# A change to a kernel

A Trainium2 kernel in Tile for eight cores. Each change is traced through the code before it is run; then its result is given, and at the end why.

## The reference

~~~python
import jax, jax.numpy as jnp
from jax import lax
import numpy as np
D_MODEL = 1024
BATCH = 1
SEQ = 2048
DEPTH = 1
MIX_W = D_MODEL
POOL_W = MIX_W // 2
POOL_GROUPS = 4
POOL_GC = POOL_W // POOL_GROUPS
POOL_WINDOWS = (2, 4, 8, 16)
RWKV_C = MIX_W - POOL_W
HEAD_N = 64
N_HEAD = RWKV_C // HEAD_N
DECAY_LORA = 64
ICLR_LORA = 64
GATE_LORA = 128
SHIFT_COLS = 3 * RWKV_C + DECAY_LORA + ICLR_LORA + GATE_LORA
IN_COLS = POOL_W + SHIFT_COLS
D_FF = ((8 * D_MODEL // 3 + 255) // 256) * 256
RMS_EPS = 1e-6
GN_EPS = 64e-5
kernel_name = "hybrid_pool_rwkv7_adaln_block"
def _rmsnorm(x, g):
    xf = x.astype(jnp.float32)
    y = xf * lax.rsqrt(jnp.mean(xf * xf, axis=-1, keepdims=True) + RMS_EPS)
    return (y * g.astype(jnp.float32)).astype(x.dtype)
def _modulate(h, shift, scale):
    return h * (1.0 + scale[:, None, :]) + shift[:, None, :]
def _token_shift(z):
    return jnp.pad(z, ((0, 0), (1, 0), (0, 0)))[:, :-1]
def _pool_mixer(u, pool_w, pool_scale):
    B, T, _ = u.shape
    uf = u.astype(jnp.float32).reshape(B, T, POOL_GROUPS, POOL_GC)
    cs = jnp.cumsum(uf, axis=1)
    t = jnp.arange(T)
    pooled = []
    for gi, w in enumerate(POOL_WINDOWS):
        csg = cs[:, :, gi]
        prev = jnp.pad(csg, ((0, 0), (w, 0), (0, 0)))[:, :T]
        cnt = jnp.minimum(t + 1, w).astype(jnp.float32)[None, :, None]
        pooled.append((csg - prev) / cnt)
    d = (jnp.stack(pooled, axis=2) - uf).astype(u.dtype)
    y = jnp.einsum('btgc,gcd->btgd', d, pool_w).reshape(B, T, POOL_W)
    return y * pool_scale
def _rwkv7_step(S, inp):
    r, w, k, v, a_vec, b_vec = inp
    sa = jnp.einsum('bhij,bhj->bhi', S, a_vec)
    S = S * w[:, :, None, :] + sa[..., None] * b_vec[:, :, None, :] + v[..., None] * k[:, :, None, :]
    y = jnp.einsum('bhij,bhj->bhi', S, r)
    return S, y
def _rwkv7_mixer(z, w0, w_decay_up, a0, w_iclr_up, w_gate_up, k_k, k_a, r_k, lnx_w, lnx_b):
    B, T, _ = z.shape
    f32 = jnp.float32
    cuts = np.cumsum([RWKV_C, RWKV_C, RWKV_C, DECAY_LORA, ICLR_LORA])
    r, k, v, xw, xa, xg = jnp.split(z, [int(i) for i in cuts], axis=-1)
    w_log = -jax.nn.softplus(-(w0 + jnp.tanh(xw) @ w_decay_up)) - 0.5
    decay = jnp.exp(-jnp.exp(w_log.astype(f32)))
    a = jax.nn.sigmoid(a0 + xa @ w_iclr_up)
    g = jax.nn.sigmoid(xg) @ w_gate_up
    heads = lambda t_: t_.astype(f32).reshape(B, T, N_HEAD, HEAD_N)
    kk = heads(k * k_k)
    kk = kk / jnp.maximum(jnp.sqrt(jnp.sum(kk * kk, axis=-1, keepdims=True)), 1e-12)
    k = k * (1.0 + (a - 1.0) * k_a)
    rh, kh, vh, wh, ah = heads(r), heads(k), heads(v), heads(decay), heads(a)
    tm = lambda t_: jnp.moveaxis(t_, 1, 0)
    S0 = jnp.zeros((B, N_HEAD, HEAD_N, HEAD_N), f32)
    _, y = lax.scan(_rwkv7_step, S0, (tm(rh), tm(wh), tm(kh), tm(vh), tm(-kk), tm(kk * ah)))
    y = jnp.moveaxis(y, 0, 1)
    mu = jnp.mean(y, axis=-1, keepdims=True)
    var = jnp.mean(jnp.square(y - mu), axis=-1, keepdims=True)
    yn = ((y - mu) * lax.rsqrt(var + GN_EPS)).reshape(B, T, RWKV_C) * lnx_w + lnx_b
    bonus = jnp.sum(rh * kh * r_k.astype(f32).reshape(N_HEAD, HEAD_N), axis=-1, keepdims=True) * vh
    out = (yn + bonus.reshape(B, T, RWKV_C)) * g
    return out.astype(z.dtype)
def setup_float32(seed: int = 0) -> dict:
    key = jax.random.key(0)
    ks = iter(jax.random.split(key, 32))
    f32 = jnp.float32
    nrm = lambda shape, s: jax.random.normal(next(ks), shape, f32) * s
    uni = lambda shape, lo, hi: jax.random.uniform(next(ks), shape, f32, lo, hi)
    L, D, C = DEPTH, D_MODEL, RWKV_C
    return {
        "x": nrm((BATCH, SEQ, D), 1.0),
        "c": nrm((BATCH, D), 1.0),
        "ada_w": nrm((L, D, 6 * D), D ** -0.5),
        "ada_b": nrm((L, 6 * D), 0.02),
        "norm1_g": 1.0 + nrm((L, D), 0.02),
        "w_in": nrm((L, D, IN_COLS), D ** -0.5),
        "mu_shift": uni((L, SHIFT_COLS), 0.05, 0.95),
        "pool_w": nrm((L, POOL_GROUPS, POOL_GC, POOL_GC), POOL_GC ** -0.5),
        "pool_scale": 1.0 + nrm((L, POOL_W), 0.1),
        "w0": uni((L, C), -6.0, -1.0),
        "w_decay_up": nrm((L, DECAY_LORA, C), 0.5 * DECAY_LORA ** -0.5),
        "a0": nrm((L, C), 0.1),
        "w_iclr_up": nrm((L, ICLR_LORA, C), 0.5 * ICLR_LORA ** -0.5),
        "w_gate_up": nrm((L, GATE_LORA, C), GATE_LORA ** -0.5),
        "k_k": 0.85 + nrm((L, C), 0.02),
        "k_a": 1.0 + nrm((L, C), 0.02),
        "r_k": nrm((L, C), 0.1),
        "lnx_w": 1.0 + nrm((L, C), 0.02),
        "lnx_b": nrm((L, C), 0.02),
        "w_out": nrm((L, MIX_W, D), MIX_W ** -0.5),
        "norm2_g": 1.0 + nrm((L, D), 0.02),
        "w_ffn_gu": nrm((L, D, 2 * D_FF), D ** -0.5),
        "w_ffn_down": nrm((L, D_FF, D), D_FF ** -0.5),
        "final_g": 1.0 + nrm((D,), 0.02),
    }
def reference_float32(x, c, ada_w, ada_b, norm1_g, w_in, mu_shift, pool_w, pool_scale, w0, w_decay_up, a0,
              w_iclr_up, w_gate_up, k_k, k_a, r_k, lnx_w, lnx_b, w_out, norm2_g, w_ffn_gu,
              w_ffn_down, final_g):
    c_act = jax.nn.silu(c)
    for i in range(DEPTH):
        mod = c_act @ ada_w[i] + ada_b[i]
        sh1, sc1, g1, sh2, sc2, g2 = jnp.split(mod, 6, axis=-1)
        h = _modulate(_rmsnorm(x, norm1_g[i]), sh1, sc1)
        z = h @ w_in[i]
        u_pool = z[..., :POOL_W]
        zr = z[..., POOL_W:]
        zr = zr + (_token_shift(zr) - zr) * mu_shift[i]
        y_pool = _pool_mixer(u_pool, pool_w[i], pool_scale[i])
        y_rwkv = _rwkv7_mixer(zr, w0[i], w_decay_up[i], a0[i], w_iclr_up[i], w_gate_up[i],
                              k_k[i], k_a[i], r_k[i], lnx_w[i], lnx_b[i])
        mix = jnp.concatenate([y_pool, y_rwkv], axis=-1) @ w_out[i]
        x = x + g1[:, None, :] * mix
        h2 = _modulate(_rmsnorm(x, norm2_g[i]), sh2, sc2)
        gate, up = jnp.split(h2 @ w_ffn_gu[i], 2, axis=-1)
        x = x + g2[:, None, :] * ((jax.nn.silu(gate) * up) @ w_ffn_down[i])
    return _rmsnorm(x, final_g)
_drawn_inputs = setup_float32
def setup_float32(seed=0):
    import zlib
    import numpy as np
    out = dict(_drawn_inputs(seed))
    spreads = {}
    factors = {'norm1_g': 4.846,
     'w_decay_up': 10.176,
     'a0': 5.698,
     'k_a': 3.525,
     'lnx_w': 200.0,
     'lnx_b': 200.0,
     'norm2_g': 20.513,
     'final_g': 24.374,
     'pool_scale': 6.029,
     'k_k': 64.0}
    for name, (base, spread) in spreads.items():
        noise = np.random.default_rng([zlib.crc32(name.encode()), seed]).standard_normal(out[name].shape)
        drawn = base * np.exp(spread * noise) if base else spread * noise
        out[name] = __import__('jax').numpy.asarray(drawn.astype(out[name].dtype))
    for name, factor in factors.items():
        out[name] = (out[name] * factor).astype(out[name].dtype)
    return out
def setup_inputs():
    return {k: jnp.asarray(v).astype(jnp.bfloat16) for k, v in setup_float32(0).items()}
def reference(**inputs):
    out = reference_float32(**{k: v.astype(jnp.float32) for k, v in inputs.items()})
    return jax.tree.map(lambda v: v.astype(jnp.bfloat16), out)
~~~

## The kernel

This version passes the check below.

~~~python
import ml_dtypes
import numpy as np
import concourse.bass as bass
import concourse.tile as tile
from concourse import mybir
from concourse.libnrt import PhysicalAddress, get_dma_mask_from_physical, logical_to_physical_core_id
BF = mybir.dt.bfloat16
F32 = mybir.dt.float32
AF = mybir.ActivationFunctionType
ALU = mybir.AluOpType
NCORE = 8
GROUPS = [list(range(NCORE))]
D = 1024
KD = 8
T = 2048
NT = T // NCORE
HALO = 16
NX = NT + HALO
POOL_W = 512
RC = 512
NP = 4
NCH = NT // 64
NU = NP * NCH
FF = 2816
NF = FF // 128
FA = 2
FB = 16
WINDOWS = (2, 4, 8, 16)
LAM = float(np.exp(-0.5))
RMS_EPS = 1e-6
GN_EPS = 64e-5
def input_shard_spec():
    return {}
def _bf(a):
    return np.ascontiguousarray(np.asarray(a, np.float32).astype(ml_dtypes.bfloat16))
def _constants():
    ident = np.eye(128)
    blk = np.kron(np.eye(2), np.ones((64, 64)))
    ones = np.ones((128, 128))
    ci = np.concatenate([np.eye(64) - 1.0 / 64] * 2, axis=0)
    r = np.arange(64)
    strict = (r[:, None] < r[None, :]).astype(np.float32)
    incl = (r[:, None] <= r[None, :]).astype(np.float32)
    low = (r[:, None] > r[None, :]).astype(np.float32)
    m = np.concatenate([-0.5 * strict, -0.5 * incl, strict, incl, -0.5 * low], axis=1)
    mask = np.concatenate([m, m], axis=0)
    reset = np.ones((128, NT))
    reset[:, ::64] = 0.0
    eye2 = np.concatenate([np.eye(64)] * 2, axis=0)
    sel = np.kron(np.eye(2), np.ones((64, 1)))
    return _bf(np.concatenate([ident, ones, ci, mask, reset, eye2, sel, blk], axis=1))
def _percore():
    tab = np.zeros((NCORE, 80), np.float32)
    for c in range(NCORE):
        tab[c, 0] = 1.0 if c > 0 else 0.0
        for q in range(7):
            tab[c, 1 + q] = 1.0 if q < c else 0.0
            tab[c, 65 + q] = 0.0 if q < c else 1.0
    return tab
def _poolfix():
    tab = np.zeros((NCORE, 64), np.float32)
    for c in range(NCORE):
        for g, w in enumerate(WINDOWS):
            for t in range(16):
                tab[c, g * 16 + t] = 1.0 / min(c * NT + t + 1, w)
    return tab
def kernel(tc, ins, outs):
    nc = tc.nc
    out = outs[0]
    pid = nc.partition_id()
    V, S, P, G, Q = nc.vector, nc.scalar, nc.tensor, nc.gpsimd, nc.sync
    cst_np = _constants()
    NCST = cst_np.shape[1]
    cst_d = nc.inline_tensor(cst_np, name="cst")
    core_d = nc.inline_tensor(_percore(), name="pcore")
    pfix_d = nc.inline_tensor(_poolfix(), name="pfix")
    x = ins["x"][0]
    ada_w = ins["ada_w"][0]
    w_in = ins["w_in"][0]
    from contextlib import ExitStack
    ctx = ExitStack()
    with ctx:
        cp = ctx.enter_context(tc.sbuf_pool(name="cp", bufs=1))
        ps = ctx.enter_context(tc.psum_pool(name="ps", bufs=1))
        gup = ExitStack()
        wgp = gup.enter_context(tc.sbuf_pool(name="wgp", bufs=1, side="right"))
        def psum(tag, shape, dt=F32):
            return ps.tile(shape, dt, name=tag, tag=tag, bufs={"a": 3, "b": 5}[tag])
        def ct(shape, dt, name):
            return cp.tile(shape, dt, name=name)
        cst = ct([128, NCST], BF, "cst")
        off = [0]
        def cut(n):
            off[0] += n
            return cst[:, off[0] - n:off[0]]
        ident, ones, ci, mask, reset, eye2, sel, blk = cut(128), cut(128), cut(64), cut(320), cut(NT), cut(64), cut(2), cut(128)
        pcore = ct([128, 80], F32, "pcore")
        pfix = ct([128, 64], F32, "pfix")
        par = ct([128, 80], F32, "par")
        xT = ct([128, KD, NT], BF, "xT")
        mixT = ct([128, KD, NT], BF, "mixT")
        gm1 = ct([128, 8], F32, "gm1")
        sh1 = ct([128, 8], F32, "sh1")
        m2 = ct([128, NCORE, 4], F32, "m2")
        m2s = ct([128, 4], F32, "m2s")
        two = ct([1, 1], BF, "two")
        g2b = ct([128, D], BF, "g2b")
        gm2 = ct([128, 8], F32, "gm2")
        mh = ct([128, 1], F32, "mh")
        w_out = wgp.tile([128, KD, D], BF, name="w_out")
        guA = wgp.tile([128, KD, 2, FA * 128], BF, name="guA")
        zctx = ExitStack()
        zp = zctx.enter_context(tc.sbuf_pool(name="zp", bufs=1))
        def zt(shape, dt, name, bufs=1):
            return zp.tile(shape, dt, name=name, tag=name, bufs=bufs)
        zwctx = ExitStack()
        zwp = zwctx.enter_context(tc.sbuf_pool(name="zw", bufs=1, side="right"))
        def zw(shape, dt, name, bufs=1):
            return zwp.tile(shape, dt, name=name, tag=name, bufs=bufs)
        win = zw([128, KD, POOL_W + 3 * RC + 256], BF, "win")
        sxctx = ExitStack()
        sxp = sxctx.enter_context(tc.sbuf_pool(name="sx", bufs=1, side="right"))
        def sx(shape, dt, name, bufs=1):
            return sxp.tile(shape, dt, name=name, tag=name, bufs=bufs)
        LC = POOL_W + 3 * RC
        xr = sx([128, 2, D], BF, "xr")
        xh = sx([HALO, D], BF, "xh")
        ada = sx([128, KD, 6, 128], BF, "ada")
        stc = sx([8, 128], BF, "stc")
        stg = sx([128, 128], BF, "stg")
        adab = sx([1, 6, 128], BF, "adab")
        adar = ada_w.rearrange("(k p) n -> p k n", p=128)
        winr = w_in.rearrange("(k p) n -> p k n", p=128)
        hb = ((pid + 7) % 8) * NT + (NT - HALO)
        S.dma_start(out=stc[:], in_=ins["c"].rearrange("a (n p) -> (a n) p", p=128))
        S.dma_start(out=cst[:, 0:128], in_=cst_d[:, 0:128])
        for j in (0, 1):
            Q.dma_start(out=ada[:, :, j, :], in_=adar[:, :, bass.ds(pid * 128 + j * D, 128)])
        Q.dma_start(out=xh[:], in_=x[bass.ds(hb, HALO), :])
        Q.dma_start(out=xr[:], in_=x[bass.ds(pid * NT, NT), :].rearrange("(b p) d -> p b d", p=128))
        G.dma_start(out=adab[:], in_=ins["ada_b"].rearrange("a (j n) -> a j n", j=6)[:, :, bass.ds(pid * 128, 128)])
        G.dma_start(out=pcore[:], in_=core_d[bass.ds(pid, 1), :].broadcast_to([128, 80]))
        Q.dma_start(out=cst[:, 128:], in_=cst_d[:, 128:])
        cact = zt([128, 8], BF, "cact")
        cth = zt([128, 8], F32, "cth")
        ptc = psum("b", [128, 8], BF)
        P.transpose(ptc[:], stc[:], ident[0:8, 0:8])
        S.activation(cth[:], ptc[:], AF.Tanh, scale=0.5)
        V.scalar_tensor_tensor(cact[:], cth[:], 1.0, ptc[:], ALU.add, ALU.mult)
        row = 0
        prow = {}
        for i, (nm, n) in enumerate((("norm1_g", 8), ("mu_shift", 14), ("w0", 4), ("a0", 4), ("k_k", 4), ("k_a", 4), ("r_k", 4),
                                     ("norm2_g", 8), ("pool_scale", 4), ("lnx_w", 4), ("lnx_b", 4))):
            prow[nm] = row
            (S if i % 2 else Q).dma_start(out=stg[row:row + n, :], in_=ins[nm].rearrange("a (n p) -> (a n) p", p=128))
            row += n
        npar = row
        wdec = zt([128, 2, RC], BF, "wdec")
        wgt = zt([128, RC], BF, "wgt")
        pw = zt([128, 4, 128], BF, "pw")
        V.memset(wdec[64:128, 0, :], 0.0)
        V.memset(wdec[0:64, 1, :], 0.0)
        G.dma_start(out=wdec[0:64, 0, :], in_=ins["w_decay_up"][0])
        G.dma_start(out=wdec[64:128, 1, :], in_=ins["w_iclr_up"][0])
        G.dma_start(out=wgt[:], in_=ins["w_gate_up"][0])
        G.dma_start(out=pfix[:], in_=pfix_d[bass.ds(pid, 1), :].broadcast_to([128, 64]))
        G.dma_start(out=pw[:], in_=ins["pool_w"][0].rearrange("g c d -> c g d"))
        Q.dma_start(out=win[:, :, LC:LC + 256], in_=winr[:, :, LC:LC + 256])
        for c0 in (2 * RC, RC, 3 * RC):
            Q.dma_start(out=win[:, :, c0:c0 + RC], in_=winr[:, :, c0:c0 + RC])
        for j in range(2, 6):
            Q.dma_start(out=ada[:, :, j, :], in_=adar[:, :, bass.ds(pid * 128 + j * D, 128)])
        Q.dma_start(out=win[:, :, 0:POOL_W], in_=winr[:, :, 0:POOL_W])
        gur = ins["w_ffn_gu"][0].rearrange("(k p) (o n) -> p k o n", p=128, o=2)
        def load_gu(dst, f0, f1):
            b = 0 if f0 < FA else FA if f0 < FB else FB
            for o in range(2):
                Q.dma_start(out=dst[:, :, o, (f0 - b) * 128:(f1 - b) * 128], in_=gur[:, :, o, f0 * 128:f1 * 128])
        Q.dma_start(out=w_out[:], in_=ins["w_out"][0].rearrange("(k p) n -> p k n", p=128))
        load_gu(guA, 0, FA)
        def evac(dst, src):
            nc.any.tensor_copy(dst, src)
        V.memset(mh[:], -0.5)
        V.memset(two[:], 2.0)
        def mod_local(j0, n, snd):
            pm = psum("b", [128, 8])
            for j in range(n):
                for k in range(KD):
                    P.matmul(pm[:, j:j + 1], lhsT=ada[:, k, j0 + j, :], rhs=cact[:, k:k + 1], start=(k == 0), stop=False)
                P.matmul(pm[:, j:j + 1], lhsT=adab[:, j0 + j, :], rhs=two[:], start=False, stop=True)
            V.tensor_scalar(snd, pm[:, 0:n], 0.5, None, ALU.mult)
        m1s = sx([128, 2], F32, "m1s")
        m1 = sx([128, NCORE, 2], F32, "m1")
        mod_local(0, 2, m1s[:])
        sq = sx([128, D], BF, "sq", 2)
        sqb = sx([128, D], BF, "sq", 2)
        sst = sx([128, 4], F32, "sst")
        V.memset(sst[:, 2:3], 1.0)
        V.memset(sst[:, 3:4], 1.0)
        S.activation(sq[0:HALO], xh[:], AF.Square, accum_out=sst[0:HALO, 2:3])
        S.activation(sq[:], xr[:, 0], AF.Square, accum_out=sst[:, 0:1])
        V.tensor_tensor_reduce(sqb[:], xr[:, 1], xr[:, 1], 1.0, 0.0, ALU.mult, ALU.add, sst[:, 1:2])
        V.tensor_scalar(sst[:, 0:3], sst[:, 0:3], 1.0 / D, RMS_EPS, ALU.mult, ALU.add)
        with tc.collective(replica_groups=GROUPS, shared_outs=[m1[:]], sems=1) as cc:
            inc = cc.remote_dma_broadcast_einops(m1[:], m1s[:], remote_sem=cc.sems[0], repeat="R p f -> S p R f")
            cc.wait_inc(cc.sems[0], inc, acquire=[m1[:]])
        G.tensor_tensor(sst[:, 0:3], sst[:, 0:3], mh[:].broadcast_to([128, 3]), ALU.pow)
        for kk in range(0, KD, 2):
            pt = psum("b", [128, 2, NT], BF)
            for k in (kk, kk + 1):
                for b in range(2):
                    P.transpose(pt[:, k - kk, b * 128:b * 128 + 128], xr[:, b, k * 128:k * 128 + 128], ident)
            evac(xT[:, kk:kk + 2, :], pt[:])
        ptp = psum("b", [128, 128], BF)
        P.transpose(ptp[:, 0:npar], stg[0:npar, :], ident[0:npar, 0:npar])
        V.tensor_copy(par[:, 0:npar], ptp[:, 0:npar])
        def prm(nm, i):
            return par[:, prow[nm] + i:prow[nm] + i + 1]
        def prms(nm, n=4):
            return par[:, prow[nm]:prow[nm] + n]
        omm = ct([128, 14], F32, "omm")
        V.tensor_scalar(omm[:], prms("mu_shift", 14), -1.0, 1.0, ALU.mult, ALU.add)
        hw = ct([128, 2, 4], F32, "hw")
        V.tensor_scalar(hw[:, 0], prms("w0"), 0.5, None, ALU.mult)
        V.tensor_scalar(hw[:, 1], prms("a0"), 0.5, None, ALU.mult)
        hka = ct([128, 4], F32, "hka")
        oka = ct([128, 4], F32, "oka")
        V.tensor_scalar(hka[:], prms("k_a"), 0.5, None, ALU.mult)
        V.tensor_scalar(oka[:], prms("k_a"), -0.5, 1.0, ALU.mult, ALU.add)
        V.tensor_copy(sh1[:], m1[:, :, 0])
        V.scalar_tensor_tensor(gm1, m1[:, :, 1], 1.0, prms("norm1_g", 8), ALU.add, ALU.mult)
        dgr = sx([128, 3, 128], BF, "dgr")
        S.activation(dgr[:, 1], ident, AF.Copy, scale=sst[:, 1:2])
        for i in (2, 0):
            V.tensor_scalar(dgr[:, i], ident, sst[:, i:i + 1], None, ALU.mult)
        hT = zt([128, KD, NX], BF, "hT")
        for k in range(KD):
            px = psum("ab"[k % 2], [128, 512])
            P.matmul(px[:, 0:HALO], lhsT=xh[:, k * 128:k * 128 + 128], rhs=dgr[0:HALO, 2, 0:HALO], start=True, stop=True)
            for b in range(2):
                P.matmul(px[:, HALO + b * 128:HALO + b * 128 + 128], lhsT=xr[:, b, k * 128:k * 128 + 128], rhs=dgr[:, b], start=True, stop=True)
            if k % 2:
                S.activation(hT[:, k, :], px[:, 0:NX], AF.Identity, scale=gm1[:, k:k + 1], bias=sh1[:, k:k + 1])
            else:
                V.tensor_scalar(hT[:, k, :], px[:, 0:NX], gm1[:, k:k + 1], sh1[:, k:k + 1], ALU.mult, ALU.add)
        for k in (0, 4):
            V.tensor_scalar(hT[:, k:k + 4, 0:HALO], hT[:, k:k + 4, 0:HALO], pcore[:, 0:1], None, ALU.mult)
        def zcols(c0):
            pz = psum("a", [128, 512])
            for k in range(KD):
                P.matmul(pz[:, 0:NT + 1], lhsT=win[:, k, c0:c0 + 128], rhs=hT[:, k, HALO - 1:NX], start=(k == 0), stop=(k == KD - 1))
            return pz
        def shifted(c0, dst):
            i = (c0 - POOL_W) // 128
            pz = zcols(c0)
            t = zt([128, NT], F32, "zs", 2)
            S.activation(t[:], pz[:, 0:NT], AF.Copy, scale=prm("mu_shift", i))
            V.scalar_tensor_tensor(dst, pz[:, 1:NT + 1], omm[:, i:i + 1], t[:], ALU.mult, ALU.add)
        l1 = zt([128, NT], BF, "l1")
        l2 = zt([128, NT], BF, "l2")
        shifted(LC, l1[:])
        S.activation(l1[0:64, :], l1[0:64, :], AF.Tanh)
        H2 = (slice(0, 64), slice(64, 128))
        snd = zt([128, NP, 128], BF, "snd")
        QY, XG, GT, GW, GB = ([None] * NP for _ in range(5))
        late = []
        def ch(ap):
            return ap.rearrange("p (c t) -> p c t", t=64)
        def bc(ap, n=64):
            return ap.unsqueeze(2).broadcast_to([128, ap.shape[1], n])
        kTs, aTs, css, rnbs = [], [], [], []
        for q in range(NP):
            kT = zt([128, NT], BF, f"kT{q}")
            shifted(POOL_W + RC + q * 128, kT[:])
            ksq = zt([128, NT], BF, "ksq", 2)
            S.activation(ksq[:], kT[:], AF.Square, scale=prm("k_k", q))
            pu = psum("b", [128, 512])
            P.matmul(pu[:, 0:NT], lhsT=wdec[:, 0, q * 128:q * 128 + 128], rhs=l1[:], start=True, stop=True)
            P.matmul(pu[:, NT:2 * NT], lhsT=wdec[:, 1, q * 128:q * 128 + 128], rhs=l1[:], start=True, stop=True)
            sg = zt([128, NT], F32, "sg", 2)
            aT = zt([128, NT], BF, f"aT{q}")
            S.activation(sg[:], pu[:, 0:NT], AF.Tanh, bias=hw[:, 0, q:q + 1], scale=0.5)
            S.activation(aT[:], pu[:, NT:2 * NT], AF.Tanh, bias=hw[:, 1, q:q + 1], scale=0.5)
            G.tensor_scalar(sg[:], sg[:], 1.0, None, ALU.add)
            pk = psum("b", [128, 2, 2])
            for b in range(2):
                P.matmul(pk[:, b, :], lhsT=ksq[:, b * 128:b * 128 + 128], rhs=sel, start=True, stop=True)
            rn = zt([128, 2, 2], F32, "rn", 2)
            rnb = zt([128, 2, 2], BF, f"rnb{q}")
            V.tensor_scalar(rn[:], pk[:], 1e-24, None, ALU.max)
            G.tensor_tensor(rnb[:], rn[:], mh[:].unsqueeze(2).broadcast_to([128, 2, 2]), ALU.pow)
            rnbs.append(rnb)
            cs = zt([128, NT], F32, f"cs{q}")
            V.tensor_tensor_scan(cs[:], reset, sg[:], 0.0, ALU.mult, ALU.add)
            kTs.append(kT)
            aTs.append(aT)
            css.append(cs)
        mod_local(2, 4, m2s[:])
        sxctx.close()
        exctx = ExitStack()
        exp_ = exctx.enter_context(tc.sbuf_pool(name="ex", bufs=1, side="right"))
        def ex(shape, dt, name, bufs=1):
            return exp_.tile(shape, dt, name=name, tag=name, bufs=bufs)
        def spread(pr, t):
            for b in range(2):
                for i, h in enumerate(H2):
                    P.matmul(pr[h, b * 128:b * 128 + 128], lhsT=t[:, b, i:i + 1].broadcast_to([128, 64]), rhs=ident, start=True, stop=True)
        def pair(q):
            rT = zt([128, NT], BF, "rT", 4)
            vT = zt([128, NT], BF, "vT", 4)
            kT, aT, cs = kTs[q], aTs[q], css[q]
            shifted(POOL_W + q * 128, rT[:])
            csv = ch(cs[:])
            Ep = zt([128, NCH, 66], BF, "Ep", 2)
            Em = zt([128, NT], BF, "Em", 2)
            lamc = zt([128, NCH], F32, "lamc", 2)
            lamn = zt([128, NCH], F32, "lamn", 2)
            G.memset(Ep[:, :, 0:2], 1.0)
            S.activation(Ep[:, :, 2:66], csv, AF.Exp, scale=-0.5 * LAM)
            S.activation(Em[:], cs[:], AF.Exp, scale=0.5 * LAM)
            S.activation(lamc[:], csv[:, :, 63], AF.Exp, scale=-0.5 * LAM)
            kp = zt([128, NT], BF, "kp", 4)
            V.tensor_scalar(kp[:], aT[:], hka[:, q:q + 1], oka[:, q:q + 1], ALU.mult, ALU.add)
            V.tensor_tensor(kp[:], kp[:], kT[:], ALU.mult)
            yield
            shifted(POOL_W + 2 * RC + q * 128, vT[:])
            kkn = zt([128, NT], BF, "kkn", 2)
            pr = psum("b", [128, 512])
            spread(pr, rnbs[q])
            V.scalar_tensor_tensor(kkn[:], kT[:], prm("k_k", q), pr[:, 0:NT], ALU.mult, ALU.mult)
            AR = zt([128, NCH, 128], BF, "AR", 4)
            Bt = zt([128, NT], BF, "Bt", 4)
            Kt = zt([128, NT], BF, "Kt", 4)
            Bh = zt([128, NT], BF, "Bh", 4)
            Kh = zt([128, NT], BF, "Kh", 4)
            V.tensor_tensor(AR[:, :, 0:64], ch(kkn[:]), Ep[:, :, 1:65], ALU.mult)
            V.scalar_tensor_tensor(Bt[:], aT[:], 1.0, kkn[:], ALU.add, ALU.mult)
            V.tensor_tensor(Bt[:], Bt[:], Em[:], ALU.mult)
            V.tensor_tensor(Kt[:], kp[:], Em[:], ALU.mult)
            V.tensor_tensor(AR[:, :, 64:128], ch(rT[:]), Ep[:, :, 2:66], ALU.mult)
            G.tensor_scalar(lamn[:], lamc[:], -0.5, None, ALU.mult)
            G.tensor_tensor(ch(Bh[:]), ch(Bt[:]), bc(lamn[:]), ALU.mult)
            G.tensor_tensor(ch(Kh[:]), ch(Kt[:]), bc(lamc[:]), ALU.mult)
            dg = zt([128, NCH, 64], BF, "dg", 4)
            G.tensor_tensor(dg[:], eye2.unsqueeze(1).broadcast_to([128, NCH, 64]), bc(lamc[:]), ALU.mult)
            yield
            W = ex([128, NCH, 320], BF, "W", 4)
            tk = ex([128, NCH, 320], BF, "tk", 4)
            N = zt([128, NCH, 192], BF, "N", 8)
            for c in range(NCH):
                cl = slice(c * 64, c * 64 + 64)
                pw_ = psum("b", [128, 512])
                for lo, hi, A, B in ((0, 128, Bt[:, cl], AR[:, c, :]), (128, 256, Kt[:, cl], AR[:, c, :]), (256, 320, AR[:, c, 0:64], Bt[:, cl])):
                    for h in H2:
                        P.matmul(pw_[h, lo:hi], lhsT=A[h], rhs=B[h], start=True, stop=True)
                V.tensor_tensor(W[:, c, :], pw_[:, 0:320], mask, ALU.mult)
            G.tensor_tensor(N[:, :, 64:128], W[:, :, 0:64], eye2.unsqueeze(1).broadcast_to([128, NCH, 64]), ALU.add)
            yield
            pn = [psum("b", [128, 512]) for _ in range(2)]
            for c in range(NCH):
                o = (c % 2) * 192
                for lo, A, B in ((0, 256, 0), (128, 0, 256)):
                    for h in H2:
                        P.matmul(pn[c // 2][h, o + lo:o + lo + 64], lhsT=W[h, c, A:A + 64], rhs=W[h, c, B:B + 64], start=True, stop=True)
            for g in range(2):
                pv = pn[g][:, 0:384].rearrange("p (c b i) -> p c b i", c=2, b=3)
                nv = N[:, 2 * g:2 * g + 2, :].rearrange("p c (b i) -> p c b i", b=3)
                evac(nv[:, :, 0:3:2, :], pv[:, :, 0:3:2, :])
            yield
            for g in range(2):
                pt = psum("b", [128, 512])
                for c in (2 * g, 2 * g + 1):
                    cl = slice(c * 64, c * 64 + 64)
                    o = (c % 2) * 256
                    for i, (A, B) in enumerate(((vT[:, cl], ci), (Bh[:, cl], eye2), (Kh[:, cl], eye2), (AR[:, c, 0:64], eye2))):
                        for h in H2:
                            P.matmul(pt[h, o + i * 64:o + i * 64 + 64], lhsT=A[h], rhs=B[h], start=True, stop=True)
                evac(tk[:, 2 * g:2 * g + 2, 0:256], pt[:].rearrange("p (c f) -> p c f", c=2))
            for it in range(5):
                last = it == 4
                N2 = zt([128, NCH, 192], BF, "N", 8)
                for g in range(2):
                    pn = psum("b", [128, 512])
                    for c in (2 * g, 2 * g + 1):
                        o = (c % 2) * 192
                        lo = 64 if last else 0
                        for h in H2:
                            P.matmul(pn[h, o + lo:o + 128], lhsT=N[h, c, 128:192], rhs=N[h, c, lo:128], start=True, stop=False)
                        for h in H2:
                            P.matmul(pn[h, o + 64:o + 128], lhsT=eye2[h], rhs=N[h, c, 64:128], start=False, stop=True)
                        if not last:
                            for h in H2:
                                P.matmul(pn[h, o + 128:o + 192], lhsT=N[h, c, 0:64], rhs=N[h, c, 128:192], start=True, stop=True)
                    pv = pn[:, 0:384].rearrange("p (c f) -> p c f", c=2)
                    sl = slice(64, 128) if last else slice(0, 192)
                    evac(N2[:, 2 * g:2 * g + 2, sl], pv[:, :, sl])
                N = N2
                if it == 1:
                    pm = psum("b", [128, 512])
                    for c in range(NCH):
                        for h in H2:
                            P.matmul(pm[h, c * 64:c * 64 + 64], lhsT=W[h, c, 128:192], rhs=tk[h, c, 0:64], start=True, stop=True)
                    evac(tk[:, :, 256:320], pm[:, 0:256].rearrange("p (c f) -> p c f", c=NCH))
                yield
            pu = psum("b", [128, NCH, 128])
            for c in range(NCH):
                for h in H2:
                    P.matmul(pu[h, c, :], lhsT=N[h, c, 64:128], rhs=tk[h, c, 192:320], start=True, stop=True)
            Ub = zt([128, NCH, 128], BF, "Ub", 4)
            evac(Ub[:], pu[:])
            yield
            X = zt([128, 7, 128], BF, f"XG{q}")
            p3 = psum("b", [128, NCH, 128])
            for c in range(NCH):
                s = (c + 3) % 4
                for h in H2:
                    if c == 0:
                        P.matmul(p3[h, s, 0:64], lhsT=tk[h, c, 64:128], rhs=Ub[h, c, 0:64], start=True, stop=False)
                    else:
                        P.matmul(p3[h, s, 0:64], lhsT=Ub[h, c, 0:64], rhs=tk[h, c, 64:128], start=True, stop=False)
                for h in H2:
                    P.matmul(p3[h, s, 0:64], lhsT=eye2[h], rhs=dg[h, c, :], start=False, stop=True)
                for h in H2:
                    P.matmul(p3[h, s, 64:128], lhsT=tk[h, c, 64:128], rhs=Ub[h, c, 64:128], start=True, stop=False)
                for h in H2:
                    P.matmul(p3[h, s, 64:128], lhsT=tk[h, c, 128:192], rhs=tk[h, c, 0:64], start=False, stop=True)
            evac(X[:, 0:4, :], p3[:])
            XG[q] = X
            yield
            for c in range(1, NCH):
                px = psum("b", [128, 512])
                for h in H2:
                    P.matmul(px[h, 0:128], lhsT=X[h, c - 1, 0:64], rhs=X[h, 2 + c, :], start=True, stop=False)
                for h in H2:
                    P.matmul(px[h, 64:128], lhsT=eye2[h], rhs=X[h, c - 1, 64:128], start=False, stop=True)
                evac(X[:, 3 + c, :], px[:, 0:128])
                yield
            pg = psum("b", [128, NCH, 64])
            for c in range(NCH):
                for h in H2:
                    P.matmul(pg[h, c, :], lhsT=X[h, 3 + c, 0:64], rhs=eye2[h], start=True, stop=True)
            gt = zt([128, 3, 64], BF, f"GT{q}")
            V.tensor_copy(snd[:, q, 0:64], pg[:, 3, :])
            G.tensor_copy(snd[:, q, 64:128], X[:, 6, 64:128])
            S.copy(gt[:], pg[:, 0:3, :])
            GT[q] = gt
            def outputs():
                p4 = psum("b", [128, NCH, 128])
                for c in range(NCH):
                    for h in H2:
                        P.matmul(p4[h, c, 0:64], lhsT=eye2[h], rhs=AR[h, c, 64:128], start=True, stop=False)
                    for h in H2:
                        P.matmul(p4[h, c, 0:64], lhsT=Ub[h, c, 0:64], rhs=W[h, c, 64:128], start=False, stop=True)
                    for h in H2:
                        P.matmul(p4[h, c, 64:128], lhsT=Ub[h, c, 64:128], rhs=W[h, c, 64:128], start=True, stop=False)
                    for h in H2:
                        P.matmul(p4[h, c, 64:128], lhsT=tk[h, c, 0:64], rhs=W[h, c, 192:256], start=False, stop=True)
                qy = zt([128, NCH, 128], BF, f"QY{q}")
                evac(qy[:], p4[:])
                QY[q] = qy
            def gates():
                pb = psum("b", [128, 512])
                rkk = zt([128, NT], BF, "rkk", 4)
                V.scalar_tensor_tensor(rkk[:], rT[:], prm("r_k", q), kp[:], ALU.mult, ALU.mult)
                P.matmul(pb[:, 0:NT], lhsT=wgt[:, q * 128:q * 128 + 128], rhs=l2[:], start=True, stop=True)
                P.matmul(pb[:, NT:2 * NT], lhsT=blk, rhs=rkk[:], start=True, stop=True)
                gw = zt([128, NT], BF, f"gw{q}")
                gb = zt([128, NT], BF, f"gb{q}")
                S.activation(gw[:], pb[:, 0:NT], AF.Copy, scale=prm("lnx_w", q))
                V.tensor_tensor(gb[:], pb[:, NT:2 * NT], vT[:], ALU.mult)
                V.scalar_tensor_tensor(gb[:], gb[:], prm("lnx_b", q), pb[:, 0:NT], ALU.add, ALU.mult)
                GW[q] = gw
                GB[q] = gb
            late.append((outputs, gates))
        def mixer():
            mb = zt([128, NP, NX], F32, "mb")
            for g, w in enumerate(WINDOWS):
                pz = psum("a", [128, 512])
                for k in range(KD):
                    P.matmul(pz[:, 0:NX], lhsT=win[:, k, g * 128:g * 128 + 128], rhs=hT[:, k, :], start=(k == 0), stop=(k == KD - 1))
                u = mb[:, g % 2]
                S.copy(u, pz[:, 0:NX])
                s = u
                n, m = 1, 0
                while n < w:
                    s2 = mb[:, 2 + m % 2]
                    m += 1
                    V.tensor_tensor(s2[:, 2 * n - 1:NX], s[:, 2 * n - 1:NX], s[:, n - 1:NX - n], ALU.add)
                    s = s2
                    n *= 2
                yield
                dT = zt([128, NT], BF, "dT", 2)
                hd = zt([128, HALO], F32, "phd", 2)
                V.tensor_tensor(hd[:], s[:, HALO:2 * HALO], pfix[:, g * 16:g * 16 + 16], ALU.mult)
                V.tensor_tensor(dT[:, 0:HALO], hd[:], u[:, HALO:2 * HALO], ALU.subtract)
                V.scalar_tensor_tensor(dT[:, HALO:], s[:, 2 * HALO:], 1.0 / w, u[:, 2 * HALO:], ALU.mult, ALU.subtract)
                py = psum("a", [128, 512])
                P.matmul(py[:, 0:NT], lhsT=pw[:, g, :], rhs=dT[:], start=True, stop=True)
                S.activation(mixT[:, g, :], py[:, 0:NT], AF.Copy, scale=prm("pool_scale", g))
                yield
        todo = [(0, pair(0)), (4, pair(1)), (8, pair(2)), (12, pair(3))]
        rnd = 0
        while todo:
            for item in list(todo):
                if item[0] <= rnd and next(item[1], item) is item:
                    todo.remove(item)
            rnd += 1
        gat = ex([128, NCORE, NP, 128], BF, "gat")
        with tc.collective(replica_groups=GROUPS, shared_outs=[gat[:], m2[:]], sems=2) as cc:
            i2 = cc.remote_dma_broadcast_einops(m2[:], m2s[:], remote_sem=cc.sems[1], repeat="R p f -> S p R f")
            inc = cc.remote_dma_broadcast_einops(gat[:], snd[:], remote_sem=cc.sems[0], repeat="R p a b -> S p R a b")
            cc.wait_inc(cc.sems[1], i2, acquire=[m2[:]])
            cc.wait_inc(cc.sems[0], inc, acquire=[gat[:]])
        shifted(LC + 128, l2[:])
        S.activation(l2[:], l2[:], AF.Tanh, scale=0.5)
        V.tensor_scalar(l2[:], l2[:], 0.5, 0.5, ALU.mult, ALU.add)
        for _ in mixer():
            pass
        for f in late[0]:
            f()
        V.scalar_tensor_tensor(gm2, m2[:, :, 2], 1.0, prms("norm2_g", 8), ALU.add, ALU.mult)
        St = [ex([128, 2, 64], BF, f"St{g}") for g in range(2)]
        for g in range(2):
            V.tensor_scalar(St[g][:], gat[:, 0, 2 * g:2 * g + 2, 64:128], pcore[:, 1:2], None, ALU.mult)
        fill = [f for w in late[1:] for f in w]
        for r in range(1, NCORE - 1):
            for g in range(2):
                pp = psum("b", [128, 2, 64])
                P.matmul(pp[:], lhsT=ident, rhs=gat[:, r, 2 * g:2 * g + 2, 64:128], start=True, stop=False)
                for q in range(2):
                    for h in H2:
                        P.matmul(pp[h, q, :], lhsT=gat[h, r, 2 * g + q, 0:64], rhs=St[g][h, q, :], start=False, stop=(q == 1))
                V.copy_predicated(St[g][:], pcore[:, 1 + r:2 + r].bitcast(mybir.dt.int32).unsqueeze(2).broadcast_to([128, 2, 64]), pp[:])
            fill.pop(0)()
        for hf in range(2):
            pg = psum("b", [128, 512])
            for d in range(4):
                dc = hf * 4 + d
                dgb = zt([128, 128], BF, "dgb", 2)
                G.tensor_scalar(dgb[:], ident, m2[:, dc, 3:4], None, ALU.mult)
                P.matmul(pg[:, d * 128:d * 128 + 128], lhsT=ones, rhs=dgb[:], start=True, stop=True)
            S.copy(g2b[:, hf * 512:hf * 512 + 512], pg[:])
        sc = ex([128, NP, 3, 64], BF, "sc")
        for g in range(2):
            pS = psum("b", [128, 2, 4, 64])
            for q in (2 * g, 2 * g + 1):
                P.matmul(pS[:, q % 2, 0:3, :], lhsT=ident, rhs=XG[q][:, 3:6, 64:128], start=True, stop=False)
                for c in range(3):
                    for h in H2:
                        P.matmul(pS[h, q % 2, c, :], lhsT=GT[q][h, c, :], rhs=St[g][h, q % 2, :], start=False, stop=(c == 2))
            evac(sc[:, 2 * g:2 * g + 2], pS[:, :, 0:3, :])
        pY, ygw = [], []
        ysq = ex([128, NP, NT], BF, "ysq")
        pv = psum("b", [128, 2, NP, 2])
        for g in range(2):
            py = psum("b", [128, 2, NT])
            for q in (2 * g, 2 * g + 1):
                P.matmul(py[:, q % 2, :], lhsT=ident, rhs=QY[q][:, :, 64:128], start=True, stop=False)
                for c in range(NCH):
                    for h in H2:
                        st = St[g][h, q % 2, :] if c == 0 else sc[h, q, c - 1, :]
                        P.matmul(py[h, q % 2, c * 64:c * 64 + 64], lhsT=st, rhs=QY[q][h, c, 0:64], start=False, stop=(c == NCH - 1))
            S.activation(ysq[:, 2 * g:2 * g + 2, :], py[:], AF.Square)
            for q in (2 * g, 2 * g + 1):
                yg = ex([128, NT], BF, f"yg{q}")
                V.tensor_tensor(yg[:], py[:, q % 2, :], GW[q][:], ALU.mult)
                ygw.append(yg)
                for b in range(2):
                    P.matmul(pv[:, b, q, :], lhsT=ysq[:, q, b * 128:b * 128 + 128], rhs=sel, start=True, stop=True)
        gv = ex([128, 16], F32, "gv")
        gh = ex([128, 16], F32, "gh")
        gy = [ex([128, 16], F32, f"gy{i}") for i in range(2)]
        gt_ = ex([128, 16], F32, "gt_")
        vr = ex([128, 2, NP, 2], BF, "vr")
        V.tensor_scalar(gv[:], pv[:].rearrange("p b q h -> p (b q h)"), 1.0 / 64, GN_EPS, ALU.mult, ALU.add)
        V.tensor_scalar(gy[0][:].bitcast(mybir.dt.int32), gv[:].bitcast(mybir.dt.int32), -0.5, 1597463007.0, ALU.mult, ALU.add)
        V.tensor_scalar(gh[:], gv[:], -0.5, None, ALU.mult)
        for i in range(2):
            y = gy[i % 2][:]
            V.tensor_tensor(gt_[:], y, y, ALU.mult)
            V.tensor_tensor(gt_[:], gt_[:], gh[:], ALU.mult)
            V.scalar_tensor_tensor(vr[:].rearrange("p b q h -> p (b q h)") if i == 1 else gy[1 - i % 2][:], gt_[:], 1.5, y, ALU.add, ALU.mult)
        for q in range(NP):
            pr = psum("b", [128, 512])
            spread(pr, vr[:, :, q, :])
            t = ex([128, NT], BF, "ytmp", 2)
            V.tensor_tensor(t[:], pr[:, 0:NT], ygw[q][:], ALU.mult)
            (G if q % 2 else V).tensor_tensor(mixT[:, 4 + q, :], t[:], GB[q][:], ALU.add)
        exctx.close()
        zwctx.close()
        zctx.close()
        wop = gup.enter_context(tc.sbuf_pool(name="wo", bufs=1, side="right"))
        guB = wop.tile([128, KD, 2, (FB - FA) * 128], BF, name="guB")
        load_gu(guB, FA, 10)
        load_gu(guB, 10, FB)
        bctx = ExitStack()
        bp = bctx.enter_context(tc.sbuf_pool(name="bp", bufs=1))
        def bt(shape, dt, name, bufs=1):
            return bp.tile(shape, dt, name=name, tag=name, bufs=bufs)
        guC = bt([128, KD, 2, (NF - FB) * 128], BF, "guC")
        load_gu(guC, FB, NF)
        def gu(k, o, f):
            t, f0 = (guA, 0) if f < FA else (guB, FA) if f < FB else (guC, FB)
            return t[:, k, o, (f - f0) * 128:(f - f0) * 128 + 128]
        w_dn = bt([128, NF, D], BF, "w_dn")
        dnr = ins["w_ffn_down"][0].rearrange("(k p) n -> p k n", p=128)
        for f0, f1 in ((0, 6), (6, 12), (12, 17), (17, 22)):
            Q.dma_start(out=w_dn[:, f0:f1, :], in_=dnr[:, f0:f1, :])
        fgb = bt([128, D], BF, "fgb")
        Q.dma_start(out=fgb[:], in_=ins["final_g"].rearrange("(a n) -> a n", a=1).broadcast_to([128, D]))
        x1T = bt([128, KD, NT], BF, "x1T")
        h2T = bt([128, KD, NT], BF, "h2T")
        sq2 = bt([128, KD, NT], BF, "sq2")
        pss = [psum("a", [128, 8]) for _ in range(2)]
        for dc in range(KD):
            po = psum("b", [128, 512])
            for k in range(KD):
                P.matmul(po[:, 0:NT], lhsT=w_out[:, k, dc * 128:dc * 128 + 128], rhs=mixT[:, k, :], start=(k == 0), stop=(k == KD - 1))
            V.scalar_tensor_tensor(x1T[:, dc, :], po[:, 0:NT], m2[:, dc, 0:1], xT[:, dc, :], ALU.mult, ALU.add)
            S.activation(sq2[:, dc, :], x1T[:, dc, :], AF.Square)
        for b in range(2):
            for k in range(KD):
                P.matmul(pss[b][:, 0:1], lhsT=sq2[:, k, b * 128:b * 128 + 128], rhs=ones[:, 0:1], start=(k == 0), stop=(k == KD - 1))
        ms2 = bt([128, 2], F32, "ms2")
        rsb = bt([128, 2], BF, "rsb")
        rs2 = bt([128, NT], BF, "rs2")
        for b in range(2):
            V.tensor_scalar(ms2[:, b:b + 1], pss[b][:, 0:1], 1.0 / D, RMS_EPS, ALU.mult, ALU.add)
        G.tensor_tensor(rsb[:], ms2[:], mh[:].broadcast_to([128, 2]), ALU.pow)
        pr = psum("b", [128, 512])
        for b in range(2):
            P.matmul(pr[:, b * 128:b * 128 + 128], lhsT=rsb[:, b:b + 1].broadcast_to([128, 128]), rhs=ident, start=True, stop=True)
        V.tensor_copy(rs2[:], pr[:, 0:NT])
        xn2 = bt([128, KD, NT], BF, "xn2")
        for k in range(KD):
            V.tensor_tensor(xn2[:, k, :], x1T[:, k, :], rs2[:], ALU.mult)
            if k % 2:
                S.activation(h2T[:, k, :], xn2[:, k, :], AF.Identity, scale=gm2[:, k:k + 1], bias=m2[:, k, 1:2])
            else:
                V.tensor_scalar(h2T[:, k, :], xn2[:, k, :], gm2[:, k:k + 1], m2[:, k, 1:2], ALU.mult, ALU.add)
        act = bt([128, NF, NT], BF, "act")
        for f in range(NF):
            pf = psum("a", [128, 512])
            for k in range(KD):
                P.matmul(pf[:, 0:NT], lhsT=gu(k, 0, f), rhs=h2T[:, k, :], start=(k == 0), stop=(k == KD - 1))
            for k in range(KD):
                P.matmul(pf[:, NT:2 * NT], lhsT=gu(k, 1, f), rhs=h2T[:, k, :], start=(k == 0), stop=(k == KD - 1))
            sg = bt([128, NT], BF, "sg", 2)
            S.activation(sg[:], pf[:, 0:NT], AF.Silu)
            V.tensor_tensor(act[:, f, :], sg[:], pf[:, NT:2 * NT], ALU.mult)
            V.tensor_tensor(w_dn[:, f, :], w_dn[:, f, :], g2b[:], ALU.mult)
        gup.close()
        ob = bt([128, 2, D], BF, "ob")
        with tc.sbuf_pool(name="fin", bufs=1, side="right") as fp:
            ov = out[0].rearrange("(r b p) d -> b p r d", b=2, p=128)
            for b in range(2):
                fin = fp.tile([128, NCORE - 1, D], BF, name=f"fin{b}")
                ssf = bt([128, 4], F32, "ssf", 2)
                pys = []
                for n in range(2):
                    py = psum("b", [128, 512])
                    pys.append(py)
                    for f in range(NF):
                        P.matmul(py[:], lhsT=act[:, f, b * 128:b * 128 + 128], rhs=w_dn[:, f, n * 512:n * 512 + 512], start=(f == 0), stop=False)
                    for d in range(4):
                        dc = n * 4 + d
                        P.matmul(py[:, d * 128:d * 128 + 128], lhsT=x1T[:, dc, b * 128:b * 128 + 128], rhs=ident, start=False, stop=(d == 3))
                    junk = bt([128, 512], F32, "junk", 2)
                    S.activation(junk[:], py[:], AF.Square, accum_out=ssf[:, n:n + 1])
                V.tensor_tensor(ssf[:, 2:3], ssf[:, 0:1], ssf[:, 1:2], ALU.add)
                V.tensor_scalar(ssf[:, 2:3], ssf[:, 2:3], 1.0 / D, RMS_EPS, ALU.mult, ALU.add)
                G.tensor_tensor(ssf[:, 3:4], ssf[:, 2:3], mh[:, 0:1], ALU.pow)
                for n in range(2):
                    V.scalar_tensor_tensor(ob[:, b, n * 512:n * 512 + 512], pys[n][:], ssf[:, 3:4], fgb[:, n * 512:n * 512 + 512], ALU.mult, ALU.mult)
                with tc.collective(replica_groups=GROUPS, shared_outs=[fin[:]], sems=2, stream=f"out{b}") as cc:
                    for arm in tc.SwitchCoreId([mybir.EngineType.Pool, mybir.EngineType.SP], n=128):
                        rank = arm.logical % NCORE
                        first = arm.logical - rank
                        def phys(r):
                            return logical_to_physical_core_id(first + r, arm.node_id_4)
                        def mask(r):
                            return get_dma_mask_from_physical(phys(r), phys(0))
                        def near(r):
                            return int(mask(r).bit_count() == 16)
                        if rank:
                            to = PhysicalAddress.from_phys(phys(0), node_id=arm.node_id_4)
                            cc.remote_dma(fin[:, rank - 1, :], ob[:, b, :], remote_sem=cc.sems[near(rank)], pid=to.pnc, routing_id=to.rid, dma_engine_mask=mask(rank))
                        else:
                            cc.wait_entry_barrier(synchronizes=[fin[:]])
                            Q.dma_start(out=ov[b, :, 0], in_=ob[:, b, :])
                            for side in (1, 0):
                                rs = [r for r in range(1, NCORE) if near(r) == side]
                                cc.wait_inc(cc.sems[side], sum(mask(r).bit_count() for r in rs), acquire=[fin[:, r - 1, :] for r in rs])
                                for r in rs:
                                    Q.dma_start(out=ov[b, :, r], in_=fin[:, r - 1, :])
        bctx.close()
~~~

## The check

Each version is built for the chip and then run in the instruction-level simulator with its race detector on. The run must end, and the outputs must be finite and agree with the reference within bounds. A version can fail by a data race, a semaphore race, a deadlock, NaN or inf, wrong values, a read of memory that it has not written, or a refusal by the build. The simulator fills memory that was never written with NaN and refuses most reads of bytes that still belong to an earlier tile. Tile gives a tile its slot at its first write; tiles of one tag take their slots in the order in which the code first writes them, while other ready work may be reordered; a deadlock over slots is found when the kernel is built.

## Change 1, to the kernel above

~~~diff
--- before.py
+++ after.py
@@ -102,7 +102,6 @@
         gm1 = ct([128, 8], F32, "gm1")
         sh1 = ct([128, 8], F32, "sh1")
         m2 = ct([128, NCORE, 4], F32, "m2")
-        m2s = ct([128, 4], F32, "m2s")
         two = ct([1, 1], BF, "two")
         g2b = ct([128, D], BF, "g2b")
         gm2 = ct([128, 8], F32, "gm2")
@@ -211,6 +210,10 @@
                 for b in range(2):
                     P.transpose(pt[:, k - kk, b * 128:b * 128 + 128], xr[:, b, k * 128:k * 128 + 128], ident)
             evac(xT[:, kk:kk + 2, :], pt[:])
+        dgr = sx([128, 3, 128], BF, "dgr")
+        S.activation(dgr[:, 1], ident, AF.Copy, scale=sst[:, 1:2])
+        for i in (2, 0):
+            V.tensor_scalar(dgr[:, i], ident, sst[:, i:i + 1], None, ALU.mult)
         ptp = psum("b", [128, 128], BF)
         P.transpose(ptp[:, 0:npar], stg[0:npar, :], ident[0:npar, 0:npar])
         V.tensor_copy(par[:, 0:npar], ptp[:, 0:npar])
@@ -218,21 +221,8 @@
             return par[:, prow[nm] + i:prow[nm] + i + 1]
         def prms(nm, n=4):
             return par[:, prow[nm]:prow[nm] + n]
-        omm = ct([128, 14], F32, "omm")
-        V.tensor_scalar(omm[:], prms("mu_shift", 14), -1.0, 1.0, ALU.mult, ALU.add)
-        hw = ct([128, 2, 4], F32, "hw")
-        V.tensor_scalar(hw[:, 0], prms("w0"), 0.5, None, ALU.mult)
-        V.tensor_scalar(hw[:, 1], prms("a0"), 0.5, None, ALU.mult)
-        hka = ct([128, 4], F32, "hka")
-        oka = ct([128, 4], F32, "oka")
-        V.tensor_scalar(hka[:], prms("k_a"), 0.5, None, ALU.mult)
-        V.tensor_scalar(oka[:], prms("k_a"), -0.5, 1.0, ALU.mult, ALU.add)
         V.tensor_copy(sh1[:], m1[:, :, 0])
         V.scalar_tensor_tensor(gm1, m1[:, :, 1], 1.0, prms("norm1_g", 8), ALU.add, ALU.mult)
-        dgr = sx([128, 3, 128], BF, "dgr")
-        S.activation(dgr[:, 1], ident, AF.Copy, scale=sst[:, 1:2])
-        for i in (2, 0):
-            V.tensor_scalar(dgr[:, i], ident, sst[:, i:i + 1], None, ALU.mult)
         hT = zt([128, KD, NX], BF, "hT")
         for k in range(KD):
             px = psum("ab"[k % 2], [128, 512])
@@ -245,6 +235,15 @@
                 V.tensor_scalar(hT[:, k, :], px[:, 0:NX], gm1[:, k:k + 1], sh1[:, k:k + 1], ALU.mult, ALU.add)
         for k in (0, 4):
             V.tensor_scalar(hT[:, k:k + 4, 0:HALO], hT[:, k:k + 4, 0:HALO], pcore[:, 0:1], None, ALU.mult)
+        omm = ct([128, 14], F32, "omm")
+        V.tensor_scalar(omm[:], prms("mu_shift", 14), -1.0, 1.0, ALU.mult, ALU.add)
+        hw = ct([128, 2, 4], F32, "hw")
+        V.tensor_scalar(hw[:, 0], prms("w0"), 0.5, None, ALU.mult)
+        V.tensor_scalar(hw[:, 1], prms("a0"), 0.5, None, ALU.mult)
+        hka = ct([128, 4], F32, "hka")
+        oka = ct([128, 4], F32, "oka")
+        V.tensor_scalar(hka[:], prms("k_a"), 0.5, None, ALU.mult)
+        V.tensor_scalar(oka[:], prms("k_a"), -0.5, 1.0, ALU.mult, ALU.add)
         def zcols(c0):
             pz = psum("a", [128, 512])
             for k in range(KD):
@@ -261,7 +260,7 @@
         shifted(LC, l1[:])
         S.activation(l1[0:64, :], l1[0:64, :], AF.Tanh)
         H2 = (slice(0, 64), slice(64, 128))
-        snd = zt([128, NP, 128], BF, "snd")
+        snd = zt([128, NP * 128 + 8], BF, "snd")
         QY, XG, GT, GW, GB = ([None] * NP for _ in range(5))
         late = []
         def ch(ap):
@@ -295,7 +294,7 @@
             kTs.append(kT)
             aTs.append(aT)
             css.append(cs)
-        mod_local(2, 4, m2s[:])
+        mod_local(2, 4, snd[:, NP * 128:].bitcast(F32))
         sxctx.close()
         exctx = ExitStack()
         exp_ = exctx.enter_context(tc.sbuf_pool(name="ex", bufs=1, side="right"))
@@ -440,8 +439,8 @@
                 for h in H2:
                     P.matmul(pg[h, c, :], lhsT=X[h, 3 + c, 0:64], rhs=eye2[h], start=True, stop=True)
             gt = zt([128, 3, 64], BF, f"GT{q}")
-            V.tensor_copy(snd[:, q, 0:64], pg[:, 3, :])
-            G.tensor_copy(snd[:, q, 64:128], X[:, 6, 64:128])
+            V.tensor_copy(snd[:, q * 128:q * 128 + 64], pg[:, 3, :])
+            G.tensor_copy(snd[:, q * 128 + 64:q * 128 + 128], X[:, 6, 64:128])
             S.copy(gt[:], pg[:, 0:3, :])
             GT[q] = gt
             def outputs():
@@ -505,12 +504,11 @@
                 if item[0] <= rnd and next(item[1], item) is item:
                     todo.remove(item)
             rnd += 1
-        gat = ex([128, NCORE, NP, 128], BF, "gat")
-        with tc.collective(replica_groups=GROUPS, shared_outs=[gat[:], m2[:]], sems=2) as cc:
-            i2 = cc.remote_dma_broadcast_einops(m2[:], m2s[:], remote_sem=cc.sems[1], repeat="R p f -> S p R f")
-            inc = cc.remote_dma_broadcast_einops(gat[:], snd[:], remote_sem=cc.sems[0], repeat="R p a b -> S p R a b")
-            cc.wait_inc(cc.sems[1], i2, acquire=[m2[:]])
+        gat = ex([128, NCORE, NP * 128 + 8], BF, "gat")
+        with tc.collective(replica_groups=GROUPS, shared_outs=[gat[:]], sems=1) as cc:
+            inc = cc.remote_dma_broadcast_einops(gat[:], snd[:], remote_sem=cc.sems[0], repeat="R p f -> S p R f")
             cc.wait_inc(cc.sems[0], inc, acquire=[gat[:]])
+        gv4 = gat[:, :, 0:NP * 128].rearrange("p r (q f) -> p r q f", q=NP)
         shifted(LC + 128, l2[:])
         S.activation(l2[:], l2[:], AF.Tanh, scale=0.5)
         V.tensor_scalar(l2[:], l2[:], 0.5, 0.5, ALU.mult, ALU.add)
@@ -518,18 +516,19 @@
             pass
         for f in late[0]:
             f()
+        V.tensor_copy(m2[:], gat[:, :, NP * 128:].bitcast(F32))
         V.scalar_tensor_tensor(gm2, m2[:, :, 2], 1.0, prms("norm2_g", 8), ALU.add, ALU.mult)
         St = [ex([128, 2, 64], BF, f"St{g}") for g in range(2)]
         for g in range(2):
-            V.tensor_scalar(St[g][:], gat[:, 0, 2 * g:2 * g + 2, 64:128], pcore[:, 1:2], None, ALU.mult)
+            V.tensor_scalar(St[g][:], gv4[:, 0, 2 * g:2 * g + 2, 64:128], pcore[:, 1:2], None, ALU.mult)
         fill = [f for w in late[1:] for f in w]
         for r in range(1, NCORE - 1):
             for g in range(2):
                 pp = psum("b", [128, 2, 64])
-                P.matmul(pp[:], lhsT=ident, rhs=gat[:, r, 2 * g:2 * g + 2, 64:128], start=True, stop=False)
+                P.matmul(pp[:], lhsT=ident, rhs=gv4[:, r, 2 * g:2 * g + 2, 64:128], start=True, stop=False)
                 for q in range(2):
                     for h in H2:
-                        P.matmul(pp[h, q, :], lhsT=gat[h, r, 2 * g + q, 0:64], rhs=St[g][h, q, :], start=False, stop=(q == 1))
+                        P.matmul(pp[h, q, :], lhsT=gv4[h, r, 2 * g + q, 0:64], rhs=St[g][h, q, :], start=False, stop=(q == 1))
                 V.copy_predicated(St[g][:], pcore[:, 1 + r:2 + r].bitcast(mybir.dt.int32).unsqueeze(2).broadcast_to([128, 2, 64]), pp[:])
             fill.pop(0)()
         for hf in range(2):
~~~

### Trace

**Step 1. The diff, hunk by hunk.**
- `m2s`, 16 bytes per partition in `cp`, is removed.
- `dgr` and its three writers move up, ahead of `ptp`.
- `omm`, `hw`, `hka` and `oka` move down, behind the two HALO scalings of `hT`.
- `snd` goes from `[128, NP, 128]` to `[128, NP * 128 + 8]`, which is 520 bf16.
- `mod_local(2, 4, ...)` writes `snd[:, NP * 128:].bitcast(F32)`.
- `pair` writes `snd` with flat column indices.
- `gat` becomes `[128, 8, 520]`. The collective keeps one shared output, one semaphore, one broadcast and one wait. `gv4` is a view of the first 512 columns.
- `m2` is now filled by `V.tensor_copy(m2[:], gat[:, :, NP * 128:].bitcast(F32))`.
- The readers of `gat` in the state chain use `gv4`.

**Step 2. The move of `dgr`.** Its operands are `ident`, a cut of `cst[:, 0:128]`, and `sst`. Column 2 is written by the `xh` square with `accum_out`, column 0 by the `xr[:, 0]` square, and column 1 by `tensor_tensor_reduce`. They are scaled by `V.tensor_scalar(sst[:, 0:3], ...)` and raised by `G.tensor_tensor(sst[:, 0:3], ..., ALU.pow)`. All of these lines still stand above the new place, so Tile sees the read after the write across Pool, ScalarE and VectorE. `dgr` is in `sx`, opened long before and closed after `mod_local(2, 4, ...)`. No PSUM tag is taken by these lines, so the order of tags "a" and "b" is unchanged.

**Step 3. The move of `omm`, `hw`, `hka`, `oka`.** Does anything read one of them between the old place and the new?
- The `hT` loop reads `gm1`, `sh1`, `dgr`, `xh` and `xr`; the scaling reads `pcore`.
- `omm` is first read in `shifted`, whose first call is `shifted(LC, l1[:])`, below.
- `hw` is first read in the loop over `q`, and `hka`/`oka` inside `pair`.
- `prm`, `prms` and `par` are defined above the new place.

No name is used before its assignment, and no read precedes its write.

**Step 4. The f32 tail of `snd`: shape and alignment.** `snd[:, 512:]` is 8 bf16, or 16 bytes, per partition. As F32 that is `[128, 4]`. The start is byte 1024 of the row and the row is 1040 bytes, both multiples of 4. SBUF slots are padded well beyond 4 bytes, so the Trainium skill's page on SBUF, which asks an operand to start at a multiple of its element size, is met. In `mod_local` the writer is `V.tensor_scalar(snd, pm[:, 0:n], 0.5, None, ALU.mult)` with n = 4: `[128, 4]` F32 from PSUM into `[128, 4]` F32 in SBUF. There is one PSUM input on VectorE, which is legal. The parameter is named `snd` and shadows the outer tile only inside the function, where the outer one is not used. In the first call the argument is `m1s[:]`, unchanged.

Whether `bitcast` accepts a change of element size is not in the printed lines; the uses in the kernel before the change keep 4 bytes. The last dimension is contiguous and divides evenly, the shape such a view needs.

**Step 5. Are all 520 columns written before the broadcast?** For q = 0, `V.tensor_copy` writes 0:64 and `G.tensor_copy` writes 64:128. For q = 1 they write 128:192 and 192:256. For q = 3 they write 384:448 and 448:512. The tail 512:520 comes from `mod_local`. The union is 0:520 without a gap or an overlap. `pg[:, 3, :]` and `X[:, 6, 64:128]` are both `[128, 64]`, matching the flat slices. The `todo` loop exhausts all four generators before the collective, so every write is traced ahead of the send.

`snd` now gets its slot at `mod_local`, earlier than before. It has its own tag with bufs=1 in `zp`, which stays open until after the mixer, so no other tile of that tag can wait for it.

**Step 6. The broadcast.** `repeat="R p f -> S p R f"` maps `snd` `[128, 520]` to `gat` `[128, 8, 520]`, so p = 128, R = 8 and f = 520. It is the pattern that `m1` and the old `m2` used. The destination run is 1040 contiguous bytes per partition, at row offsets r·1040. Rank 0 lands at 0, rank 3 at 3120 and rank 7 at 7280 through 8320, the end of the row. Nothing overlaps.

The semaphore count is the returned `inc`, not a literal, and one `wait_inc` on `sems[0]` remains. The removed wait on `sems[1]` goes with the removed `i2` broadcast, and `sems=1` matches. No increment is left without its wait, and no two broadcasts share the semaphore.

**Step 7. Half words that look like NaN.** The DMA carries the F32 tail as bf16. A low half of an F32 may have an all-ones exponent: about 1 in 256, so about 2 of 512 per core. Does this become an arithmetic NaN? The broadcast has bf16 on both sides, hence no cast and a plain copy of bytes. The only engine read of those bytes is the `m2` copy, through an F32 view, where both halves rejoin. The readers of `gat` as bf16 all go through `gv4`, bounded by `0:NP * 128`. What remains is a checker that would scan a DMA's payload as bf16; the printed lines do not show one.

**Step 8. The copy into `m2`.** `gat[:, :, 512:]` is `[128, 8, 8]` bf16 with a step of 520. As F32 it is `[128, 8, 4]` with a step of 260 and offset 256, all integral. The output `m2[:]` is `[128, 8, 4]` F32. VectorE copies F32 to F32, so the value survives. The acquire names `gat[:]`, which orders this read behind the remote writes.

Does any reader of `m2` come earlier in the code? The `gm2` line reads `m2[:, :, 2]` directly below. The `dgb` loop, the `x1T` loop and the `h2T` loop come later. `late[0]` does not use it. Rank r in column `m2[:, r, j]` still means chunk r of modulation j+2.

**Step 9. `gv4` in the state chain.** `rearrange("p r (q f) -> p r q f", q=NP)` of `[128, 8, 512]` gives steps 520, 128, 1. For r = 0 and g = 0, `gv4[:, 0, 0:2, 64:128]` is columns 64:128 and 192:256, where the q = 0 and q = 1 biases lie. For r = 3, g = 1, q = 0, `gv4[h, 3, 2, 0:64]` is columns 256:320 of rank 3, the q = 2 matrix. For r = 6, g = 1, q = 1 it is columns 384:448. The shapes in `pp` are unchanged. `gv4` clashes with no other name, for the later `gv` is separate.

**Step 10. Space.** `gat` grows by 128 bytes per partition and `snd` by 16, while `m2s` goes. A rough sum of `cp`, `zp`, `wgp`, `zw` and `ex` is near 196 KiB, so the growth does not matter.

**Step 11. Weighing.** Every byte sent is written, every read follows its acquire, and the moved blocks keep their producers above them. The riskiest new access is the F32 tail inside a bf16 tile. It is closed by `V.tensor_copy(m2[:], gat[:, :, NP * 128:].bitcast(F32))`, with `acquire=[gat[:]]` before it. The remaining doubts are the size-changing `bitcast` and a finiteness scan on DMA payloads. The forecast is that the version passes.

Verdict before the run: it passes the check (chance of passing: 74 in 100).

### Result

The version produced NaN or inf.

~~~text
concourse.bass_interp.WorkerFailure: Worker process crashed during simulation: 6 (exit code 1), 7 (exit code 1)
Worker 6 raised bass_rust.NonfiniteError: snd_328 has 3 nan elements, 0.004507211538461539%
(The other workers' errors are in this exception's `raised`, and on stderr.)
~~~

## Trying a fix

Step 7 names this fault: a finiteness check reads `snd_328` as bf16. Worker 6's 3 NaN elements among 128 * 520 = 66560 give its printed percentage; the low halves likely supply them. Typing `snd` and `gat` F32 keeps tail words whole, and finite bf16 pairs form finite F32 words.

~~~diff
--- before.py
+++ after.py
@@ -261,5 +261,6 @@
         S.activation(l1[0:64, :], l1[0:64, :], AF.Tanh)
         H2 = (slice(0, 64), slice(64, 128))
-        snd = zt([128, NP * 128 + 8], BF, "snd")
+        snd = zt([128, NP * 64 + 4], F32, "snd")
+        snb = snd[:, 0:NP * 64].bitcast(BF)
         QY, XG, GT, GW, GB = ([None] * NP for _ in range(5))
         late = []
@@ -295,5 +296,5 @@
             aTs.append(aT)
             css.append(cs)
-        mod_local(2, 4, snd[:, NP * 128:].bitcast(F32))
+        mod_local(2, 4, snd[:, NP * 64:])
         sxctx.close()
         exctx = ExitStack()
@@ -440,6 +441,6 @@
                     P.matmul(pg[h, c, :], lhsT=X[h, 3 + c, 0:64], rhs=eye2[h], start=True, stop=True)
             gt = zt([128, 3, 64], BF, f"GT{q}")
-            V.tensor_copy(snd[:, q * 128:q * 128 + 64], pg[:, 3, :])
-            G.tensor_copy(snd[:, q * 128 + 64:q * 128 + 128], X[:, 6, 64:128])
+            V.tensor_copy(snb[:, q * 128:q * 128 + 64], pg[:, 3, :])
+            G.tensor_copy(snb[:, q * 128 + 64:q * 128 + 128], X[:, 6, 64:128])
             S.copy(gt[:], pg[:, 0:3, :])
             GT[q] = gt
@@ -505,9 +506,9 @@
                     todo.remove(item)
             rnd += 1
-        gat = ex([128, NCORE, NP * 128 + 8], BF, "gat")
+        gat = ex([128, NCORE, NP * 64 + 4], F32, "gat")
         with tc.collective(replica_groups=GROUPS, shared_outs=[gat[:]], sems=1) as cc:
             inc = cc.remote_dma_broadcast_einops(gat[:], snd[:], remote_sem=cc.sems[0], repeat="R p f -> S p R f")
             cc.wait_inc(cc.sems[0], inc, acquire=[gat[:]])
-        gv4 = gat[:, :, 0:NP * 128].rearrange("p r (q f) -> p r q f", q=NP)
+        gv4 = gat[:, :, 0:NP * 64].bitcast(BF).rearrange("p r (q f) -> p r q f", q=NP)
         shifted(LC + 128, l2[:])
         S.activation(l2[:], l2[:], AF.Tanh, scale=0.5)
@@ -517,5 +518,5 @@
         for f in late[0]:
             f()
-        V.tensor_copy(m2[:], gat[:, :, NP * 128:].bitcast(F32))
+        V.tensor_copy(m2[:], gat[:, :, NP * 64:])
         V.scalar_tensor_tensor(gm2, m2[:, :, 2], 1.0, prms("norm2_g", 8), ALU.add, ALU.mult)
         St = [ex([128, 2, 64], BF, f"St{g}") for g in range(2)]
~~~

The broadcast now carries 260 F32 words per partition, the same 1040 bytes. The tail is real F32, and each matrix word takes its exponent from a finite bf16 upper half. Space, offsets, the semaphore and its count are unchanged. The new risk is `bitcast` from F32 to the narrower bf16, in particular on the strided view of `gat`; the wider direction already built, so a pass is likely. Chance of passing: 88 in 100.

The patched version passed the check.

The pass confirms that F32 typing removes the non-finite halves from what the check reads, and that `bitcast` to bf16 works on the strided `gat`. It does not show which access is scanned. The same 1040 bytes per partition are sent, so the patch only quiets the check; it was not run on a chip. No overlap or part of the change is given up. The two retyped tiles were not tested apart.

## Why change 1 failed

The deciding rule is that the simulator tests a sent tile for finiteness in the dtype in which it is declared and sent, not in the one that gave the bits their meaning. It comes from the message. The runs do not separate the tile's declared dtype from that of the broadcast's operands, since both were bf16 and both are now F32. Before the change, `m2s` and `m2` were F32 and travelled in their own broadcast.

On a chip only the checker objects: source and destination are both bf16, so the bytes move without a cast, and the only reader of those columns views them as F32 again.

The trace in hindsight. Step 7 went wrong. It asked the right question and counted correctly: "about 2 of 512 per core". It then set the suspicion aside because the engine reads rejoin the halves, and because "the printed lines do not show" a scan of the payload. That closed the step on the absence of a rule.

The stated check fails a version for NaN or inf, and does not limit this to simulated arithmetic. With about two bad patterns expected on each of eight cores, a scan would almost certainly hit.

Step 11 repeated the error: it named the right access, the F32 tail inside a bf16 tile, and closed it with the F32 read of `gat`. That line shows the values survive; it says nothing of how `snd` is judged as bf16. The runs settle the open question about a size-changing `bitcast`: the failing version reached the simulator with the widening form, and the patched version passed with the narrowing one. The shape, column and semaphore counts of steps 4 to 6, 8 and 9 hold.

To carry over. When a change packs raw F32 words into a bf16 tile to share a transfer, count how many 16-bit halves can spell NaN or inf, and expect the simulator to judge them in the dtype in which the tile is declared and sent, even if every engine reads them back as F32.
